# A change to a kernel

A Trainium2 kernel in raw Bass. Each change is traced through the code before it is run; then its result is given, and at the end why.

## The inputs

From the reference program:

~~~python
D_MODEL = 1024
BATCH = 1
SEQ = 256
DEPTH = 2
N_A_LAYERS = DEPTH // 2
N_B_LAYERS = DEPTH - N_A_LAYERS
N_DENSE = (DEPTH + 1) // 2
N_MOE = DEPTH // 2
HGRN_HEADS = 8
HGRN_HEAD_DIM = D_MODEL // HGRN_HEADS
HGRN_CHUNK = 64
NSA_HEADS = 16
NSA_KV_HEADS = 4
NSA_HPG = NSA_HEADS // NSA_KV_HEADS
NSA_HEAD_DIM = D_MODEL // NSA_HEADS
N_BRANCH = 3
CMP_BLOCK = 32
CMP_STRIDE = 16
CMP_HIDDEN = 256
SLC_BLOCK = 64
SLC_TOP = 16
WINDOW = 512
Q_BLOCK = 128
REL_BUCKETS = 32
REL_MAX_DIST = 2048
FFN_DIM = 2816
N_EXPERTS = 8
TOP_K = 2
EXPERT_DIM = 3584
NORM_EPS = 1e-6
NEG_INF = -1e30
FORCE_BONUS = 1e4
kernel_name = "hybrid_hgrn2_nsa_yoco_moe"
_drawn_inputs = setup_inputs
def setup_inputs(seed: int = 0) -> dict:
    key = jax.random.key(seed)
    ks = jax.random.split(key, 32)
    f32 = jnp.float32
    H, dh, G = NSA_HEADS, NSA_HEAD_DIM, NSA_KV_HEADS
    def nrm(k, shape, fan_in):
        return jax.random.normal(k, shape, f32) * fan_in ** -0.5
    def gain(k, shape):
        return 1.0 + 0.02 * jax.random.normal(k, shape, f32)
    return {
        'x': jax.random.normal(ks[0], (BATCH, SEQ, D_MODEL), f32),
        'norm_mix_g': gain(ks[1], (DEPTH, D_MODEL)),
        'norm_ffn_g': gain(ks[2], (DEPTH, D_MODEL)),
        'a_w_in': nrm(ks[3], (N_A_LAYERS, D_MODEL, 4 * D_MODEL), D_MODEL),
        'a_w_out': nrm(ks[4], (N_A_LAYERS, D_MODEL, D_MODEL), D_MODEL),
        'a_onorm_g': gain(ks[5], (N_A_LAYERS, HGRN_HEAD_DIM)),
        'lb_param': 0.1 * jax.random.normal(ks[6], (DEPTH, D_MODEL), f32),
        'kv_norm_g': gain(ks[7], (D_MODEL,)),
        'w_kv': nrm(ks[8], (D_MODEL, N_BRANCH * 2 * G * dh), D_MODEL),
        'k_norm_g': gain(ks[9], (N_BRANCH, dh)),
        'cmp_pos_k': 0.02 * jax.random.normal(ks[10], (CMP_BLOCK, dh), f32),
        'cmp_w1_k': nrm(ks[11], (CMP_BLOCK * dh, CMP_HIDDEN), CMP_BLOCK * dh),
        'cmp_w2_k': nrm(ks[12], (CMP_HIDDEN, dh), CMP_HIDDEN),
        'cmp_pos_v': 0.02 * jax.random.normal(ks[13], (CMP_BLOCK, dh), f32),
        'cmp_w1_v': nrm(ks[14], (CMP_BLOCK * dh, CMP_HIDDEN), CMP_BLOCK * dh),
        'cmp_w2_v': nrm(ks[15], (CMP_HIDDEN, dh), CMP_HIDDEN),
        'b_w_in': nrm(ks[16], (N_B_LAYERS, D_MODEL, H * dh + N_BRANCH * H), D_MODEL),
        'b_w_out': nrm(ks[17], (N_B_LAYERS, H * dh, D_MODEL), H * dh),
        'b_qnorm_g': gain(ks[18], (N_B_LAYERS, dh)),
        'rel_bias': 0.2 * jax.random.normal(ks[19], (REL_BUCKETS, H), f32),
        'ffn_w_gu': nrm(ks[20], (N_DENSE, D_MODEL, 2 * FFN_DIM), D_MODEL),
        'ffn_w_down': nrm(ks[21], (N_DENSE, FFN_DIM, D_MODEL), FFN_DIM),
        'moe_router': nrm(ks[22], (N_MOE, D_MODEL, N_EXPERTS), D_MODEL),
        'moe_w_gu': nrm(ks[23], (N_MOE, N_EXPERTS, D_MODEL, 2 * EXPERT_DIM), D_MODEL),
        'moe_w_down': nrm(ks[24], (N_MOE, N_EXPERTS, EXPERT_DIM, D_MODEL), EXPERT_DIM),
    }
def setup_inputs(seed=0):
    import zlib
    import numpy as np
    out = dict(_drawn_inputs(seed))
    spreads = {}
    factors = {'kv_norm_g': 5.87,
     'k_norm_g': 4.062,
     'cmp_pos_k': 22.76,
     'cmp_pos_v': 35.645,
     'b_qnorm_g': 3.703}
    for name, (base, spread) in spreads.items():
        noise = np.random.default_rng([zlib.crc32(name.encode()), seed]).standard_normal(out[name].shape)
        drawn = base * np.exp(spread * noise) if base else spread * noise
        out[name] = __import__('jax').numpy.asarray(drawn.astype(out[name].dtype))
    for name, factor in factors.items():
        out[name] = (out[name] * factor).astype(out[name].dtype)
    return out
~~~

## The kernel

This version passes the check below. Parts that the changes do not touch are left out, as marked.

~~~python
import math
from contextlib import ExitStack
import numpy as np
import concourse.bass as bass
from concourse import mybir
F32 = mybir.dt.float32
F32R = mybir.dt.float32r
I32 = mybir.dt.int32
U32 = mybir.dt.uint32
ALU = mybir.AluOpType
ACT = mybir.ActivationFunctionType
AX = mybir.AxisListType
P = 128
D = 1024
KC = D // P
T = 256
TT = T // P
BANKS = 8
RING, SLOT = 6, 2048
PAIRS = 3
HEADS_A = 8
CH = 32
NCH = T // CH
MID = CH // 2 - 1
FFN = 2816
FK = FFN // P
HB, G, HP, DH = 16, 4, 4, 64
ORDER = tuple(reversed(range(TT)))
CMP, STRIDE, HID = 32, 16, 256
NCMP = T // STRIDE - 1
# ... lines 31 to 33 left out
E, ED = 8, 3584
EK = ED // P
TILE = 96
# ... lines 37 to 65 stand in the diff
    d = np.maximum(dist, 0)
    exact = BUCKETS // 2
# ... lines 68 to 88 left out
    at, out = 0, {}
# ... lines 90 to 99 left out
ROW_MIX, ROW_FFN, ROW_KV, ROW_LB = 0, 2 * KC, 4 * KC, 5 * KC
ROW_O, ROW_Q, ROW_K, ROW_POS = 7 * KC, 7 * KC + 1, 7 * KC + 2, 7 * KC + 5
ROWS = ROW_POS + 2 * CMP * DH // P
# ... lines 103 to 106 left out
def job_table():
# ... lines 108 to 123 left out
    for tt in range(TT):
        for a in range(2):
            job(("A", tt, a))
    for tt in range(TT):
        for a in range(2):
            job(("KH", tt, a))
    for tt in range(TT):
# ... lines 131 to 166 left out
    for tt in ORDER:
# ... lines 168 to 182 left out
    for n in range(2):
        job(("gather", n), 6 + n)
    base, turns = list(used), {}
    def inner(name, bank):
# ... lines 187 to 200 stand in the diff
    names = [(n, b) for n in ("f", "i", "g", "q", "mixA") for b in range(4)]
    for j in range(FFN // 256 + 1):
        if j < FFN // 256:
            names += [("ga", j), ("up", j)]
# ... lines 205 to 219 left out
def trunk(nc, ins, out):
    J, JBASE, JTURN, JPER = job_table()
    HALVES, RAW, RAW_BASE, PAIR, PAIR_BASE = stream_table()
    CPOS, CWIDTH = layout(constants())
    ctx = ExitStack()
    with ctx:
        def sb(name, shape, dt=F32):
            return ctx.enter_context(nc.sbuf_tensor(name, shape, dt))
# ... lines 228 to 233 stand in the diff
            pass
        x_hi = sb("x_hi", [P, KC * T], F32R)
        x_lo = sb("x_lo", [P, KC * T], F32R)
        with nc.sbuf_tensor("silu_g", [P, KC, T], F32) as silu_g:
            pass
        hid = sb("hid", [P, 2, 2, 512], F32R)
        hT = sb("hT", [P, KC, T])
        xn = sb("xn", [P, KC, T])
        const = sb("const", [P, CWIDTH])
        cols = sb("cols", [P, ROWS])
        rstd = sb("rstd", [P, T])
# ... lines 245 to 250 stand in the diff
        arena = sb("arena", [P, AR])
        ps = ctx.enter_context(nc.psum_tensor("ps", [P, BANKS, 512], F32))
        scratch = nc.dram_tensor("bias_rows", (P, HB, T + P), F32, kind="Internal")
        rows_set = ctx.enter_context(nc.semaphore("rows_set"))
        item_rows = nc.dram_tensor("item_rows", (E + 2 * T // TILE, TILE, D), F32, kind="Internal")
        def K(name):
            at, n = CPOS[name]
            return const[:, at:at + n]
        def area(at, *shape, parts=P):
            n = int(np.prod(shape))
            assert at + n <= AR, (at, n)
            v = arena[0:parts, at:at + n]
            if len(shape) == 1:
                return v
            letters = "abcd"[:len(shape)]
            return v.rearrange(f"p ({' '.join(letters)}) -> p {' '.join(letters)}",
                               **{x: s for x, s in zip(letters[1:], shape[1:])})
# ... lines 268 to 314 left out
        RS = area(7360, TT * HB, 2)
# ... lines 316 to 331 stand in the diff
        first_row, second_row = area(7472, E), area(7480, E)
# ... lines 333 to 351 left out
        bank_full = [sem(f"bank_full{b}") for b in range(BANKS)]
        bank_free = [sem(f"bank_free{b}") for b in range(BANKS)]
        slot_ready = [sem(f"slot_ready{s}") for s in range(RING)]
# ... lines 355 to 357 left out
        rows_loaded, small_loaded = sem("rows_loaded"), sem("small_loaded")
        onehot_loaded, ones_row = sem("onehot_loaded"), sem("ones_row")
        eps_set = sem("eps_set")
        hi_ready = [sem(f"hi_ready{m}") for m in range(PAIRS)]
        lo_ready = [sem(f"lo_ready{m}") for m in range(PAIRS)]
        half_used, w1_used = sem("half_used"), sem("w1_used")
        x_hi_ready, x_lo_ready, hid_hi, hid_lo = sem("x_hi_ready"), sem("x_lo_ready"), sem("hid_hi"), sem("hid_lo")
# ... lines 365 to 378 left out
        keys_zero = sem("keys_zero")
        xkv_ready, shifted, keys_copied, rc_ready = sem("xkv_ready"), sem("shifted"), sem("keys_copied"), sem("rc_ready")
        gelu_ready, sq_b, rs_b, norm_b, gates_ready = [sem(n) for n in ("gelu_ready", "sq_b", "rs_b", "norm_b", "gates_ready")]
        pc_shift, pc_exp, pc_ready = sem("pc_shift"), sem("pc_exp"), sem("pc_ready")
        row_max, exp_done, weight_ready, p_ready, pv_done = [sem(n) for n in ("row_max", "exp_done", "weight_ready", "p_ready", "pv_done")]
        top_diff, top_exp, top_sig, mask_ready = sem("top_diff"), sem("top_exp"), sem("top_sig"), sem("mask_ready")
        router_scaled, tok_squared, tok_rstd_ready = sem("router_scaled"), sem("tok_squared"), sem("tok_rstd_ready")
# ... lines 386 to 392 stand in the diff
            if k:
# ... lines 394 to 399 left out
        def evacuated(eng, job):
            b, k = J[job]
            eng.wait_ge(bank_free[b], k + 1)
# ... lines 403 to 409 left out
        DN_ALONE = FFN // 256 - 1
# ... lines 411 to 414 left out
        SPLIT = [n for n in HALVES if n in PAIR]
        PAIR_USER = {m: [n for n in SPLIT if PAIR[n][0] == m] for m in range(PAIRS)}
        def make_hi(eng, name):
            src = raw_arrived(eng, name)
# ... lines 419 to 432 left out
        FIRST_FREE = sorted(range(PAIRS), key=lambda m: SPLIT.index(PAIR_USER[m][-1]))
        def users_done(eng, m):
            halves_used(eng, PAIR_USER[m][-1])
        def pair_ready(eng, name):
# ... lines 437 to 472 stand in the diff
            b, k = JTURN[name]
            return b, JBASE[b] + k + i * JPER[b]
        def state_read(eng, c):
            if (c + 1) % (NCH // TT) == 0:
                filled(eng, ("O", c // (NCH // TT), 1))
            else:
                eng.wait_ge(state_used, sum(x % (NCH // TT) != NCH // TT - 1 for x in range(1, c + 1)))
# ... lines 480 to 488 left out
        def _(sp):
# ... lines 490 to 504 left out
            def small_loads():
# ... lines 506 to 512 left out
                for half in range(2):
                    for at, src in ((ROW_Q, ins["b_qnorm_g"]), (ROW_K, ins["k_norm_g"])):
                        n = src.shape[0]
                        sp.dma_start(rows[at:at + n, DH * half:DH * half + DH], src).then_inc(rows_loaded, 16)
                row_load(ROW_POS, ins["cmp_pos_k"].rearrange("(a b) d -> a (b d)", b=2))
                row_load(ROW_POS + CMP // 2, ins["cmp_pos_v"].rearrange("(a b) d -> a (b d)", b=2))
                sp.dma_start(w_router[:, :, :], ins["moe_router"][0].rearrange("(k p) e -> p k e", p=P)).then_inc(small_loaded, 16)
                sp.dma_start(w_gate[:, :, :], ins["b_w_in"][0].rearrange("(k p) n -> p k n", p=P)[:, :, D:D + 3 * HB]).then_inc(small_loaded, 16)
                for s, n in enumerate(("cmp_w2_k", "cmp_w2_v")):
# ... lines 522 to 527 stand in the diff
                    small_loads()
                if n >= RING:
                    old = HALVES[n - RING]
                    slot_read(old)
                kind, c = name
# ... lines 533 to 538 left out
                elif kind in ("ga", "up"):
                    at = (FFN if kind == "up" else 0) + 256 * c
# ... lines 541 to 543 left out
                elif kind in ("kv0", "k", "v"):
                    at = 512 * c + (256 if kind == "v" else 0) if kind != "kv0" else 256 * c
# ... lines 546 to 548 left out
                elif kind == "w1":
                    w1 = ins["cmp_w1_k" if c < 2 else "cmp_w1_v"].rearrange("(a k p) n -> a p k n", a=2, p=P)
                    sp.dma_start(by_cols, w1[c % 2]).then_inc(slot_ready[s], 16)
                else:
                    sp.dma_start(by_cols, columns(w_out_b, 256 * c, 256)).then_inc(slot_ready[s], 16)
            evacuated(sp, ("down", 3))
            for n in range(E + 2 * T // TILE):
# ... lines 556 to 583 stand in the diff
            sp.wait_ge(routed, 1)
            n_items = sp.value_load(route[0:1, ITEMS:ITEMS + 1], min_val=E, max_val=ITEMS - 1)
            with sp.If(n_items > E):
# ... lines 587 to 595 stand in the diff
            sp.wait_ge(stored, 16 * TT)
        @block.gpsimd
        def _(pool):
# ... lines 599 to 624 left out
                pool.tensor_tensor(xn[:, 0:2, :], xn[:, 0:2, :], xn[:, 2:4, :], ALU.add).then_inc(squares_added, 1)
# ... lines 626 to 632 stand in the diff
            pool.wait_ge(router_scaled, 1)
            mix_gain = cols[:, ROW_MIX + KC:ROW_MIX + 2 * KC]
            pool.tensor_tensor(w_gate[:, :, :], w_gate[:, :, :], mix_gain.unsqueeze(2).to_broadcast([P, KC, 3 * HB]), ALU.mult).then_inc(gate_folded, 1)
# ... lines 636 to 644 left out
            for s in range(2):
                evacuated(pool, ("kv0", s))
                for par in range(2):
                    for gp in range(2):
                        dst = X2[DH * par:DH * par + DH, s, :, :].rearrange("p (j r) t -> p r j t", r=2)[:, gp, :, 0:T - par]
                        src = raw0[DH * gp:DH * gp + DH, 2 * s:2 * s + 2, par:T]
                        pool.dma_start(dst, src).then_inc(shifted, 16)
            low, high = slice(0, DH), slice(DH, P)
# ... lines 653 to 726 left out
            pool.tensor_tensor(tw[:, :, 2:3], tw[:, :, 2:3], tw_gap, ALU.subtract).then_inc(row_index, 1)
            pool.memset(spare, 0.0).then_inc(rows_free, 1)
            pool.wait_ge(rows_free, 1)
# ... lines 730 to 745 stand in the diff
                    pool.indirect_dma_start(picked_rows[tt][a], None, everything,
                                            bass.IndirectOffsetOnAxis(row_at[:, tt, a:a + 1], 0)).then_inc(rows_back[2 * tt + a], 16)
            with pool.Fori(0, n_before_last) as i:
                load_rows(i, item_rows.ap()[bass.ds(i + 1, 1)])
# ... lines 750 to 761 left out
        def _(act):
# ... lines 763 to 993 left out
            for half in range(2):
                if half:
                    heads_out(act, 3)
                for b in (2 * half, 2 * half + 1):
                    for n in (half, half + 2):
                        evacuated(act, ("OT", n))
                    x_hi_of((slice(512 * b, 512 * b + 512), OT[:, 2 * b:2 * b + 2, :].rearrange("p c t -> p (c t)")))
            refill_after(make_hi, act, ("mixB", 0))
            def token_squares(n):
                k = filled(act, ("htok", n))
# ... lines 1004 to 1017 stand in the diff
            act.wait_ge(tok_part_ready, 1)
            for tt in range(TT):
                act.activation(tok_rstd[:, tt:tt + 1], tok_ssq[:, 1, tt:tt + 1], ACT.Ln, bias=tok_part[:, tt:tt + 1], scale=1.0 / D).then_inc(act_step, 1)
            steps[0] += TT
            act.wait_ge(act_step, steps[0])
            act.activation(tok_rstd, tok_rstd, ACT.Exp, scale=-0.5).then_inc(tok_rstd_ready, 1)
# ... lines 1024 to 1073 stand in the diff
            def link(ins_):
# ... lines 1075 to 1077 left out
            dve.memset(eps[:, :], EPS).then_inc(eps_set, 1)
# ... lines 1079 to 1190 left out
            def residual(name):
                for b in range(4):
                    k = filled(dve, (name, b))
                    v = hT[:, 2 * b:2 * b + 2, :]
# ... lines 1195 to 1202 stand in the diff
                for b in range(4):
# ... lines 1204 to 1352 left out
            pv_release(dve, len(units) - 3)
# ... lines 1354 to 1365 stand in the diff
            for tt in range(TT):
# ... lines 1367 to 1386 left out
            dve.tensor_tensor(tw[:, :, 0:1], tw[:, :, 0:1], tok_rstd.unsqueeze(2), ALU.mult).then_inc(top_diff, 1)
            link(dve.memset(flag[:, 0:E], 1.0))
            for n in range(1, TURNS):
                link(dve.tensor_scalar(flag[:, E * n:E * n + E], cnt, float(TILE * n), None, ALU.is_gt))
            link(dve.tensor_tensor_scan(incl, K("ones")[:, 0:TURNS * E], flag, 0.0, ALU.mult, ALU.add))
# ... lines 1392 to 1401 stand in the diff
            dve.wait_ge(top_sig, 1)
            dve.tensor_tensor(tw[:, :, 2:3], tw[:, :, 0:1], tw[:, :, 1:2], ALU.mult).then_inc(top_sig, 1)
            for n in range(4):
                evacuated(dve, ("htok", n))
# ... lines 1406 to 1436 stand in the diff
                    dve.wait_ge(rows_back[2 * tt + a], 16)
# ... lines 1438 to 1446 left out
        def _(pe):
            ident, ones, halves = K("ident"), K("ones"), K("halves")
            def mm(o, w, x, start, stop, **kw):
                return pe.matmul(o, w, x, start=start, stop=stop, **kw)
# ... lines 1451 to 1550 left out
            for tt in range(TT):
# ... lines 1552 to 1558 left out
                for c in range(per):
# ... lines 1560 to 1568 left out
                    if gc >= 1:
                        for a in range(2):
                            evacuated(pe, ("U", gc - 1, a))
                        for h in range(HEADS_A):
                            b = banks[h // 4]
                            at = P * (h % 4) + CH * c
# ... lines 1575 to 1580 left out
            for b4 in range(4):
                pe.wait_ge(osq_ready, 4)
# ... lines 1583 to 1589 stand in the diff
                pe.wait_ge(hid_lo, j + 1)
                for k in range(2):
                    first, final = j == 0 and k == 0, j == FFN // 256 - 1 and k == 1
# ... lines 1593 to 1764 left out
            mm(ps[:, b, 2 * E:3 * E], ones, mask[:, 1, :], False, True, skip_group_check=True).then_inc(bank_full[b], 1)
            def gather(n):
                b = 6 + n
# ... lines 1768 to 1774 stand in the diff
                evacuated(pe, ("htok", n))
                evacuated(pe, ("htok", n + 2))
                free_bank(pe, ("gather", n))
                gather(n)
            pe.wait_ge(counted, 1)
            n_items = pe.value_load(route[0:1, ITEMS:ITEMS + 1], min_val=E, max_val=ITEMS - 1)
            with pe.Fori(0, n_items) as i:
                def free(name):
# ... lines 1783 to 1868 stand in the diff
    import concourse.bacc as _bacc
# ... lines 1870 to 1872 left out
    arrays, ins = {}, {}
# ... lines 1874 to 1876 left out
    for name, a in given.items():
        arrays[f"in_{name}"] = a
        ins[name] = nc.dram_tensor(f"in_{name}", a.shape, _mybir.dt.from_np(a.dtype), kind="ExternalInput").ap()
# ... lines 1880 to 1883 left out
~~~

## The check

Each version is built for the chip and then run in the instruction-level simulator with its race detector on. The run must end, and the outputs must be finite and agree with the reference within bounds. A version can fail by a data race, a semaphore race, a deadlock, NaN or inf, wrong values, a read of memory that it has not written, or a refusal by the build. The simulator fills memory that was never written with NaN and refuses most reads of bytes that still belong to an earlier tile.

## Change 1, to the kernel above

~~~diff
--- before.py
+++ after.py
@@ -37,29 +37,23 @@
 TURNS = -(-T // TILE)
 ITEMS = 16
 assert E + 2 * T // TILE < ITEMS and TURNS == 3
-WIDE = 1024
-WIDTHS = [WIDE] * (ED // WIDE) + [ED % WIDE]
-TILES = len(WIDTHS)
-BANKS_OF = [w // 512 for w in WIDTHS]
-GU_CHUNKS = [w * KC // SLOT for w in WIDTHS]
-DN_CHUNKS = [w * D // P // SLOT for w in WIDTHS]
-LAST = TILES - 1
-assert WIDTHS[LAST] == 512
-def tile_chunks(kind, j):
-    return [(kind, j, q) for q in range((DN_CHUNKS if kind == "dn" else GU_CHUNKS)[j])]
-ITEM = tile_chunks("gate", 0) + tile_chunks("up", 0)
-for _j in range(1, LAST):
-    ITEM += tile_chunks("gate", _j) + tile_chunks("dn", _j - 1) + tile_chunks("up", _j)
-ITEM += tile_chunks("gate", LAST) + tile_chunks("up", LAST) + tile_chunks("dn", LAST - 1) + tile_chunks("dn", LAST)
+GROUPS = TILE // 32
+WIDE = 1792
+TILES = ED // WIDE
+QUARTER = WIDE // 4
+ROWS_DN = WIDE // P
+PIECE = D // 4
+PIECES = WIDE // PIECE
+assert WIDE * TILES == ED and PIECE * PIECES == WIDE and ROWS_DN * D == KC * WIDE
+DEEP = 12
+def tile_chunks(kind, j, qs=range(KC)):
+    return [(kind, j, q) for q in qs]
+ITEM = tile_chunks("gate", 0) + tile_chunks("up", 0) + tile_chunks("gate", 1) + tile_chunks("dn", 0, range(KC // 2))
+ITEM += tile_chunks("up", 1) + tile_chunks("dn", 0, range(KC // 2, KC)) + tile_chunks("dn", 1)
 PER_ITEM = len(ITEM)
-HIDDEN = sum(BANKS_OF)
-TURN_AT = {("gate", j + 1, 1): j for j in range(LAST - 1)}
-TURN_AT[("gate", LAST, 1)] = LAST - 1
-TURN_AT[("dn", LAST - 1, 1)] = LAST
-GATHER_AT = {("dn", LAST - 1, 2): 0, ("dn", LAST - 1, 3): 1}
 LAG = 4
 KEPT = 6
-assert PER_ITEM % RING == 0 and PER_ITEM % PAIRS == 0
+assert PER_ITEM % DEEP == 0
 EPS = 1e-6
 HTOK = (4, 5, 0, 1)
 def bucket(dist):
@@ -187,14 +181,11 @@
         turns[name] = (bank, used[bank] - base[bank])
         used[bank] += 1
     for j in range(TILES):
-        for n in range(BANKS_OF[j]):
-            inner(("gate", j, n), n)
-            inner(("up", j, n), 2 + n)
-            inner(("hT", j, n), 6 + n if j < LAST else 7)
+        for a in range(GROUPS):
+            inner(("gate", j, a), a)
+            inner(("up", j, a), GROUPS + a)
     for b in range(2):
-        inner(("y", b), 4 + b)
-    for n in range(2):
-        inner(("gather", n), 6 + n)
+        inner(("y", b), 6 + b)
     per = [used[b] - base[b] for b in range(BANKS)]
     return jobs, base, turns, per
 def stream_table():
@@ -228,6 +219,8 @@
         def sem(name):
             return ctx.enter_context(nc.semaphore(name))
         ring = sb("ring", [P, RING, SLOT])
+        with nc.sbuf_tensor("more", [P, 2 * PAIRS, SLOT], F32) as more:
+            pass
         w_hi = sb("w_hi", [P, PAIRS, SLOT], F32R)
         w_lo = sb("w_lo", [P, PAIRS, SLOT], F32R)
         with nc.sbuf_tensor("between", [P, 2, KC * T], F32) as between:
@@ -245,6 +238,7 @@
         eps = sb("eps", [P, 1])
         w_router = sb("w_router", [P, KC, E])
         w_gate = sb("w_gate", [P, KC, 3 * HB])
+        x_gain = sb("x_gain", [P, KC])
         w2 = sb("w2", [P, 2, 2, 2, DH])
         tb = sb("tb", [BUCKETS + 1, HB])
         AR = 15500
@@ -316,16 +310,14 @@
         RW = area(7424, TT * HB, 2)
         PCT = area(7488, TT, 2, P, parts=ROWS_C)
         acc = area(2048, TT, D)
-        x_rows, item_x = area(0, TT, D), area(8000, D, parts=TILE)
+        x_rows, item_x = area(0, TT, D), area(8000, GROUPS, PIECE)
         squares = area(4096, 4, 512)
         tok_ssq, tok_rstd, tok_part = area(11122, 2, TT), area(11126, TT), area(11128, TT)
-        xg_hi = x_hi[:, 0:KC * TILE].rearrange("p (c t) -> p c t", c=KC)
-        xg_lo = x_lo[:, 0:KC * TILE].rearrange("p (c t) -> p c t", c=KC)
-        HM = area(4096, WIDE, parts=TILE)
-        SU = area(5120, WIDE, parts=TILE)
-        hid_wide = [hid[:, part, :, :].rearrange("p b n -> p (b n)") for part in range(2)]
-        hid_last = [v[:, KC * TILE:KC * TILE + 4 * TILE] for v in (x_hi, x_lo)]
-        yt = area(6144, D, parts=TILE)
+        XT = area(8768, GROUPS, KC, 32)
+        SU = area(4096, GROUPS, QUARTER)
+        HT = [between[:, j, 0:GROUPS * QUARTER].rearrange("p (a b t) -> p a b t", a=GROUPS, t=32) for j in range(TILES)]
+        yt = area(6144, GROUPS, PIECE)
+        x_mark = area(7536, 1)
         sel = area(7168, TT, TILE)
         picked_rows = [[area(11400 + 2048 * a + D * tt, D) for a in range(2)] for tt in range(TT)]
         at_row, row_hit = area(7424, TT, E), area(7440, TT, 2, E)
@@ -386,7 +378,9 @@
         tok_part_ready = sem("tok_part_ready")
         counted, routed = sem("counted"), sem("routed")
         row_index, rows_kept, rows_free, x_scattered, rows_back, combined = sem("row_index"), sem("rows_kept"), sem("rows_free"), sem("x_scattered"), [sem(f"rows_back{n}") for n in range(2 * TT)], sem("combined")
-        sel_ready, xg_hi_ready, x_rows_ready, item_x_in = [sem(n) for n in ("sel_ready", "xg_hi_ready", "x_rows_ready", "item_x_in")]
+        sel_ready, x_ready, x_rows_ready, item_x_in = [sem(n) for n in ("sel_ready", "x_ready", "x_rows_ready", "item_x_in")]
+        more_ready = [sem(f"more_ready{s}") for s in range(DEEP - RING)]
+        chunk_used, hidden_turned, x_turned = sem("chunk_used"), sem("hidden_turned"), sem("x_turned")
         stored = sem("stored")
         def free_bank(eng, job):
             b, k = J[job]
@@ -437,36 +431,26 @@
             m, k = PAIR[name]
             eng.wait_ge(lo_ready[m], k + 1)
             return w_hi[:, m, :], w_lo[:, m, :]
-        def item_arrived(eng, m, i):
-            eng.wait_ge(slot_ready[m % RING], 16 * (RAW_BASE[m % RING] + m // RING + 1) + i * (16 * PER_ITEM // RING))
-        def pair_count(m, i):
-            return PAIR_BASE[m % PAIRS] + m // PAIRS + i * (PER_ITEM // PAIRS)
-        FILLS = {}
-        for m, (kind, j, half) in enumerate(ITEM):
-            if half == GU_CHUNKS[j] - 1 and kind != "dn":
-                FILLS[m] = (kind, j, BANKS_OF[j] - 1)
+        def chunk_slot(m):
+            s = m % DEEP
+            if s < RING:
+                return ring[:, s, 0:WIDE], slot_ready[s], RAW_BASE[s]
+            s -= RING
+            return more[:, FIRST_FREE[s // 2] + PAIRS * (s % 2), 0:WIDE], more_ready[s], 0
+        def chunk_arrived(eng, m, i):
+            v, ready, before = chunk_slot(m)
+            eng.wait_ge(ready, 16 * (before + m // DEEP + 1) + i * (16 * PER_ITEM // DEEP))
+            return v
+        CHUNK_AT = {name: m for m, name in enumerate(ITEM)}
+        FILLS = {m: (kind, j, GROUPS - 1) for m, (kind, j, q) in enumerate(ITEM) if kind != "dn" and q == KC - 1}
         FILLS[PER_ITEM - 1] = ("y", 1)
         ALONE = [m for m in range(PER_ITEM) if m not in FILLS]
-        def item_half_used(eng, m, i):
+        def item_chunk_used(eng, m, i):
             if m in FILLS:
                 b, n = bank_count(FILLS[m], i)
                 eng.wait_ge(bank_full[b], n + 1)
             else:
-                eng.wait_ge(half_used, DN_ALONE + ALONE.index(m) + 1 + i * len(ALONE))
-        def item_hi(eng, m, i):
-            item_arrived(eng, m, i)
-            eng.activation(w_hi[:, m % PAIRS, :], ring[:, m % RING, :], ACT.Copy).then_inc(hi_ready[m % PAIRS], 1)
-        def item_lo(eng, m, i):
-            eng.wait_ge(hi_ready[m % PAIRS], pair_count(m, i) + 1)
-            eng.tensor_tensor(w_lo[:, m % PAIRS, :], ring[:, m % RING, :], w_hi[:, m % PAIRS, :].bitcast(F32),
-                              ALU.subtract).then_inc(lo_ready[m % PAIRS], 1)
-        def item_refill_hi(eng, m, i):
-            item_half_used(eng, m, i)
-            n = m + PAIRS
-            item_hi(eng, n % PER_ITEM, i + n // PER_ITEM)
-        def item_refill_lo(eng, m, i):
-            n = m + PAIRS
-            item_lo(eng, n % PER_ITEM, i + n // PER_ITEM)
+                eng.wait_ge(chunk_used, ALONE.index(m) + 1 + i * len(ALONE))
         def kept(eng, i):
             eng.wait_ge(rows_free, i + 1)
         def bank_count(name, i):
@@ -522,6 +506,7 @@
                     for twice in range(2):
                         sp.dma_start(w2[:, s, :, twice, :], ins[n].rearrange("(k p) d -> p k d", p=P)).then_inc(small_loaded, 16)
                 sp.dma_start(tb[0:BUCKETS, :], ins["rel_bias"]).then_inc(small_loaded, 16)
+                sp.dma_start(x_gain[:, :], ins["norm_ffn_g"][1].rearrange("(p k) -> p k", k=KC)).then_inc(small_loaded, 16)
             for n, name in enumerate(HALVES):
                 s, _k = RAW[name]
                 if n == PAIRS:
@@ -556,28 +541,27 @@
                 sp.dma_start(item_rows.ap()[n], hT[0:TILE, 0:KC // 2, :].rearrange("p c t -> p (c t)")).then_inc(rows_set, 16)
             e_gu, e_down = ins["moe_w_gu"][0], ins["moe_w_down"][0]
             def load_item(i, e, slot_free):
-                w_gu = e_gu[bass.ds(e, 1)].rearrange("o (k p) n -> p (o k) n", p=P)
-                w_dn = e_down[bass.ds(e, 1)].rearrange("o (c k p) n -> p (o c) k n", p=P, k=2)
-                for m, (kind, j, half) in enumerate(ITEM):
-                    s = m % RING
+                w_gu = e_gu[bass.ds(e, 1)].rearrange("o (p k) n -> p (o k) n", p=P)
+                w_dn = e_down[bass.ds(e, 1)].rearrange("o (j p r) d -> p (o j) (r d)", j=TILES, p=P)
+                for m, (kind, j, q) in enumerate(ITEM):
+                    v, ready, _before = chunk_slot(m)
                     slot_free(m, i)
                     if kind == "dn":
-                        sp.dma_start(ring[:, s, :].rearrange("p (k n) -> p k n", k=2),
-                                     w_dn[:, DN_CHUNKS[0] * j + half, :, :]).then_inc(slot_ready[s], 16)
+                        sp.dma_start(v, w_dn[:, j, WIDE * q:WIDE * q + WIDE]).then_inc(ready, 16)
                     else:
                         at = (ED if kind == "up" else 0) + WIDE * j
-                        n = SLOT // WIDTHS[j]
-                        sp.dma_start(ring[:, s, :].rearrange("p (k n) -> p k n", k=n),
-                                     w_gu[:, n * half:n * half + n, at:at + WIDTHS[j]]).then_inc(slot_ready[s], 16)
+                        sp.dma_start(v, w_gu[:, q, at:at + WIDE]).then_inc(ready, 16)
             def after_dense(m, i):
                 if m < RING:
                     old = [n for n in HALVES if RAW[n][0] == m][-1]
                     slot_read(old)
+                elif m < DEEP:
+                    users_done(sp, FIRST_FREE[(m - RING) // 2])
                 else:
-                    sp.wait_ge(lo_ready[(m - RING) % PAIRS], pair_count(m - RING, 0) + 1)
+                    item_chunk_used(sp, m - DEEP, 0)
             def after_item(m, i):
-                n, i = (m - RING, i) if m >= RING else (m - RING + PER_ITEM, i - 1)
-                sp.wait_ge(lo_ready[n % PAIRS], pair_count(n, i) + 1)
+                n, i = (m - DEEP, i) if m >= DEEP else (m - DEEP + PER_ITEM, i - 1)
+                item_chunk_used(sp, n, i)
             load_item(0, 0, after_dense)
             with sp.Fori(1, E) as i:
                 load_item(i, i, after_item)
@@ -587,9 +571,6 @@
                 with sp.Fori(E, n_items) as i:
                     e = sp.value_load(route[0:1, bass.ds(i, 1)], min_val=0, max_val=E - 1)
                     load_item(i, e, after_item)
-            for m in range(PAIRS):
-                after_item(m, n_items)
-                sp.dma_start(ring[:, m, 0:16], e_gu[0, 0:P, 0:16]).then_inc(slot_ready[m], 16)
             for tt in range(TT):
                 sp.wait_ge(combined, tt + 1)
                 sp.dma_start(out[0, P * tt:P * tt + P, :], acc[:, tt, :]).then_inc(stored, 16)
@@ -626,7 +607,7 @@
             evacuated(pool, ("mixA", 3))
             pool.dma_start(OH, ins["bias_onehot"]).then_inc(onehot_loaded, 16)
             add_squares(1)
-            pool.wait_ge(small_loaded, 16 * 7)
+            pool.wait_ge(small_loaded, 16 * 8)
             evacuated(pool, ("rows", 1))
             moe_gain = cols[:, ROW_FFN + KC:ROW_FFN + 2 * KC]
             pool.tensor_tensor(w_router[:, :, :], w_router[:, :, :], moe_gain.unsqueeze(2).to_broadcast([P, KC, E]), ALU.mult).then_inc(router_scaled, 1)
@@ -730,16 +711,19 @@
             n_before_last = pool.value_load(route[0:1, ITEMS + 1:ITEMS + 2], min_val=E - 1, max_val=E + 2 * T // TILE - 1)
             pool.wait_ge(x_scattered, 16 * 2 * TT)
             def load_rows(i, src):
-                for n in range(2):
-                    b, k = bank_count(("gather", n), i - 1)
-                    pool.wait_ge(bank_full[b], k + 1)
-                pool.dma_start(item_x, src.rearrange("o p d -> p (o d)")).then_inc(item_x_in, 16)
+                pool.wait_ge(x_ready, i + 1)
+                for n in range(4):
+                    pool.dma_start(item_x[32 * n:32 * n + 32, :, :],
+                                   src[:, :, PIECE * n:PIECE * n + PIECE].rearrange("o (a t) d -> t (o a) d", t=32)).then_inc(item_x_in, 16)
             def keep_rows(i):
                 for n in range(2):
                     b, k = bank_count(("y", n), i)
                     pool.wait_ge(bank_free[b], k + 1)
-                pool.dma_start(item_rows.ap()[bass.ds(i, 1)].rearrange("o p d -> p (o d)"), yt).then_inc(rows_kept, 16)
-                pool.wait_ge(rows_kept, i * 16 + 16)
+                rows_i = item_rows.ap()[bass.ds(i, 1)]
+                for n in range(4):
+                    pool.dma_start(rows_i[:, :, PIECE * n:PIECE * n + PIECE].rearrange("o (a t) d -> t (o a) d", t=32),
+                                   yt[32 * n:32 * n + 32, :, :]).then_inc(rows_kept, 16)
+                pool.wait_ge(rows_kept, i * 64 + 64)
                 pool.tensor_tensor(spare, spare, spare, ALU.add).then_inc(rows_free, 1)
             def rows_again(a):
                 for tt in range(TT):
@@ -1004,14 +988,9 @@
                 act.activation(squares[:, n, :], ps[:, k, :], ACT.Square, accum_out=tok_ssq[:, n % 2, n // 2:n // 2 + 1]).then_inc(tok_squared, 1)
             def tokens_copied(n):
                 act.activation(acc[:, n // 2, 512 * (n % 2):512 * (n % 2) + 512], ps[:, HTOK[n], :], ACT.Copy).then_inc(bank_free[HTOK[n]], 1)
-            for m in FIRST_FREE[0:2]:
-                users_done(act, m)
-                item_hi(act, m, 0)
             for n in (0, 2):
                 token_squares(n)
                 tokens_copied(n)
-            users_done(act, FIRST_FREE[2])
-            item_hi(act, FIRST_FREE[2], 0)
             for n in (1, 3):
                 token_squares(n)
             act.wait_ge(tok_squared, 4)
@@ -1024,50 +1003,33 @@
             tokens_copied(3)
             act.wait_ge(top_diff, 1)
             act.activation(tw[:, :, 0:1], tw[:, :, 0:1], ACT.Exp, scale=-1.0).then_inc(top_exp, 1)
-            def gathered_hi(n):
-                for c in range(4):
-                    at = ROW_FFN + KC + 4 * n + c
-                    last = act.activation(xg_hi[:, 4 * n + c, :], ps[:, 6 + n, TILE * c:TILE * c + TILE], ACT.Copy, scale=cols[:, at:at + 1])
-                last.then_inc(xg_hi_ready, 1)
+            act.wait_ge(small_loaded, 16 * 8)
             for n in range(2):
                 filled(act, ("gather", n))
-                gathered_hi(n)
+                for m in range(4):
+                    c = 4 * n + m
+                    last = act.activation(XT[:, :, c, :], ps[:, 6 + n, TILE * m:TILE * m + TILE].rearrange("p (a t) -> p a t", a=GROUPS),
+                                          ACT.Copy, scale=x_gain[:, c:c + 1])
+                last.then_inc(bank_free[6 + n], 1)
+            act.activation(x_mark, eps[:, :], ACT.Copy).then_inc(x_ready, 1)
             act.preload_act_table_set("silu_and_others")
             act.wait_ge(counted, 1)
             n_items = act.value_load(route[0:1, ITEMS:ITEMS + 1], min_val=E, max_val=ITEMS - 1)
             with act.Fori(0, n_items) as i:
-                def hidden_hi(j):
-                    for n in range(BANKS_OF[j]):
-                        b, k = bank_count(("hT", j, n), i)
+                for j in range(TILES):
+                    if j:
+                        act.wait_ge(hidden_turned, i * TILES + j)
+                    for a in range(GROUPS):
+                        b, k = bank_count(("gate", j, a), i)
                         act.wait_ge(bank_full[b], k + 1)
-                        dst = hid_wide[0][:, 4 * TILE * n:4 * TILE * n + 4 * TILE] if j < LAST else hid_last[0]
-                        act.activation(dst, ps[:, b, 0:4 * TILE], ACT.Copy).then_inc(hid_hi, 1)
-                for m, (kind, j, half) in enumerate(ITEM):
-                    if m == PER_ITEM - 1:
-                        for n in range(2):
-                            b, k = bank_count(("y", n), i)
-                            act.wait_ge(bank_full[b], k + 1)
-                            if n == 0:
-                                kept(act, i)
-                            act.activation(yt[:, 512 * n:512 * n + 512], ps[0:TILE, b, :], ACT.Copy).then_inc(bank_free[b], 1)
-                    item_refill_hi(act, m, i)
-                    if kind == "gate" and half == GU_CHUNKS[j] - 1:
-                        for n in range(BANKS_OF[j]):
-                            b, k = bank_count(("gate", j, n), i)
-                            act.wait_ge(bank_full[b], k + 1)
-                            if j:
-                                bu, ku = bank_count(("up", j - 1, n), i)
-                            else:
-                                bu, ku = bank_count(("up", max(t for t in range(TILES) if BANKS_OF[t] > n), n), i - 1)
-                            act.wait_ge(bank_free[bu], ku + 1)
-                            act.activation(SU[:, 512 * n:512 * n + 512], ps[0:TILE, b, :], ACT.Silu).then_inc(bank_free[b], 1)
-                    if ITEM[m] in TURN_AT:
-                        hidden_hi(TURN_AT[ITEM[m]])
-                    if ITEM[m] in GATHER_AT:
-                        n = GATHER_AT[ITEM[m]]
-                        b, k = bank_count(("gather", n), i)
-                        act.wait_ge(bank_full[b], k + 1)
-                        gathered_hi(n)
+                        act.activation(SU[:, a, :], ps[:, b, 0:QUARTER], ACT.Silu).then_inc(bank_free[b], 1)
+                for n in range(2):
+                    b, k = bank_count(("y", n), i)
+                    act.wait_ge(bank_full[b], k + 1)
+                    if n == 0:
+                        kept(act, i)
+                    groups = slice(0, 2) if n == 0 else slice(2, GROUPS)
+                    act.activation(yt[:, groups, :], ps[:, b, 0:PIECE * (2 - n)].rearrange("p (a d) -> p a d", d=PIECE), ACT.Copy).then_inc(bank_free[b], 1)
         @block.vector
         def _(dve):
             steps = [0]
@@ -1195,8 +1157,6 @@
                     dve.tensor_tensor(v, v, ps[:, k, :].rearrange("p (c t) -> p c t", c=2), ALU.add).then_inc(bank_free[k], 1)
                     if (name, b) in PAIR and (name, b) != ("mixA", 3):
                         refill(make_lo, dve, (name, b))
-                    if name == "mixB" and b in (1, 2):
-                        item_lo(dve, FIRST_FREE[b - 1], 0)
                     if name == "mixB" and b == 2:
                         dve.wait_ge(tok_squared, 2)
                         dve.tensor_scalar(tok_part, tok_ssq[:, 0, :], 1.0 / D, EPS, ALU.mult, ALU.add).then_inc(tok_part_ready, 1)
@@ -1354,12 +1314,6 @@
             input_lo(OT)
             dve.wait_ge(rows_set, 16 * (E + 2 * T // TILE))
             residual("mixB")
-            def gathered_lo(n):
-                for c in range(4):
-                    at = ROW_FFN + KC + 4 * n + c
-                    last = dve.scalar_tensor_tensor(xg_lo[:, 4 * n + c, :], ps[:, 6 + n, TILE * c:TILE * c + TILE], cols[:, at:at + 1],
-                                                    xg_hi[:, 4 * n + c, :].bitcast(F32), ALU.mult, ALU.subtract)
-                last.then_inc(bank_free[6 + n], 1)
             k = filled(dve, ("logits",))
             dve.tensor_copy(lg, ps[:, k, 0:TT * E].rearrange("p (a e) -> p a e", a=TT)).then_inc(bank_free[k], 1)
             evacuated(dve, ("logits",))
@@ -1392,10 +1346,6 @@
             link(dve.tensor_scalar(cnt[:, 0:1], incl[:, TURNS * E - 1:TURNS * E], -1.0, None, ALU.add))
             dve.tensor_copy(route[:, ITEMS + 1:ITEMS + 2], cnt[:, 0:1])
             dve.tensor_copy(route[:, ITEMS:ITEMS + 1], incl[:, TURNS * E - 1:TURNS * E]).then_inc(counted, 1)
-            item_lo(dve, FIRST_FREE[2], 0)
-            for n in range(2):
-                dve.wait_ge(xg_hi_ready, n + 1)
-                gathered_lo(n)
             dve.wait_ge(top_exp, 1)
             link(dve.tensor_scalar(tw[:, :, 1:2], tw[:, :, 0:1], 1.0, None, ALU.add))
             dve.reciprocal(tw[:, :, 1:2], tw[:, :, 1:2]).then_inc(top_sig, 1)
@@ -1406,31 +1356,24 @@
             dve.wait_ge(counted, 1)
             n_items = dve.value_load(route[0:1, ITEMS:ITEMS + 1], min_val=E, max_val=ITEMS - 1)
             with dve.Fori(0, n_items) as i:
-                def hidden_lo(j):
-                    for n in range(BANKS_OF[j]):
-                        b, k = bank_count(("hT", j, n), i)
-                        dve.wait_ge(hid_hi, FFN // 256 + i * HIDDEN + sum(BANKS_OF[:j]) + n + 1)
-                        dst, hi = (v[:, 4 * TILE * n:4 * TILE * n + 4 * TILE] for v in (hid_wide[1], hid_wide[0])) if j < LAST else (hid_last[1], hid_last[0])
-                        dve.tensor_tensor(dst, ps[:, b, 0:4 * TILE], hi.bitcast(F32), ALU.subtract).then_inc(bank_free[b], 1)
-                def hidden_product(j):
-                    for n in range(BANKS_OF[j]):
-                        b, k = bank_count(("gate", j, n), i)
+                for j in range(TILES):
+                    for a in range(GROUPS):
+                        b, k = bank_count(("gate", j, a), i)
                         dve.wait_ge(bank_free[b], k + 1)
-                        b, k = bank_count(("up", j, n), i)
+                        b, k = bank_count(("up", j, a), i)
                         dve.wait_ge(bank_full[b], k + 1)
-                        bh, kh = bank_count(("hT", j - 1, n), i) if j else bank_count(("hT", LAST, 0), i - 1)
-                        dve.wait_ge(bank_full[bh], kh + 1)
-                        dve.tensor_tensor(HM[:, 512 * n:512 * n + 512], SU[:, 512 * n:512 * n + 512], ps[0:TILE, b, :], ALU.mult).then_inc(bank_free[b], 1)
-                for m, (kind, j, half) in enumerate(ITEM):
-                    if kind == "up" and half == GU_CHUNKS[j] - 1:
-                        hidden_product(j)
-                    item_refill_lo(dve, m, i)
-                    if ITEM[m] in TURN_AT:
-                        hidden_lo(TURN_AT[ITEM[m]])
-                    if ITEM[m] in GATHER_AT:
-                        n = GATHER_AT[ITEM[m]]
-                        dve.wait_ge(xg_hi_ready, 2 * i + n + 3)
-                        gathered_lo(n)
+                        dve.tensor_tensor(SU[:, a, :], SU[:, a, :], ps[:, b, 0:QUARTER], ALU.mult).then_inc(bank_free[b], 1)
+                    for a in range(GROUPS):
+                        b, k = bank_count(("up", j, a), i)
+                        dve.wait_ge(bank_free[b], k + 1)
+                        last = dve.transpose(HT[j][:, a, :, :], SU[:, a, :].rearrange("p (f b) -> p b f", f=32))
+                    last.then_inc(hidden_turned, 1)
+                dve.wait_ge(item_x_in, i * 64 + 64)
+                for a in range(GROUPS):
+                    last = dve.transpose(XT[:, a, :, :], item_x[:, a, :].rearrange("p (f c) -> p c f", f=32))
+                last.then_inc(x_turned, 1)
+                dve.wait_ge(x_turned, i + 1)
+                dve.tensor_tensor(XT, XT, x_gain[:, :].unsqueeze(1).unsqueeze(3).to_broadcast([P, GROUPS, KC, 32]), ALU.mult).then_inc(x_ready, 1)
             dve.wait_ge(row_index, 2)
             for a in range(2):
                 for tt in range(TT):
@@ -1583,7 +1526,7 @@
                 b = free_bank(pe, ("osum", b4))
                 mm(ps[:, b, :].rearrange("p (h a t) -> p h a t", h=2, a=TT), ones, OSQ.rearrange("p a h t -> p h a t")[:, 2 * b4:2 * b4 + 2], True, True).then_inc(bank_full[b], 1)
             dense("mixA")
-            pe.wait_ge(small_loaded, 16 * 7)
+            pe.wait_ge(small_loaded, 16 * 8)
             pe.wait_ge(ones_row, 1)
             def down(j):
                 pair = pair_ready(pe, ("dn", j))
@@ -1768,7 +1711,7 @@
                 for m in range(4):
                     d = 4 * n + m
                     for tt in range(TT):
-                        last = mm(ps[:, b, TILE * m:TILE * m + TILE], acc[:, tt, P * d:P * d + P], sel[:, tt, :], tt == 0, tt == TT - 1)
+                        last = mm(ps[:, b, TILE * m:TILE * m + TILE], acc[:, tt, :].rearrange("p (f c) -> p c f", c=KC)[:, d, :], sel[:, tt, :], tt == 0, tt == TT - 1)
                 last.then_inc(bank_full[b], 1)
             pe.wait_ge(sel_ready, 2)
             for n in range(2):
@@ -1783,86 +1726,44 @@
                     b, k = bank_count(name, i)
                     pe.wait_ge(bank_free[b], k)
                     return b
-                def out_of_psum(name):
-                    b, k = bank_count(name, i)
-                    pe.wait_ge(bank_free[b], k + 1)
-                def high(m):
-                    pe.wait_ge(hi_ready[m % PAIRS], pair_count(m, i) + 1)
-                    return w_hi[:, m % PAIRS, :]
-                def low(m):
-                    pe.wait_ge(lo_ready[m % PAIRS], pair_count(m, i) + 1)
-                    return w_lo[:, m % PAIRS, :]
-                for n in range(2):
-                    pe.wait_ge(bank_free[6 + n], JBASE[6 + n] + i * JPER[6 + n])
-                def turned_hidden(j):
-                    for n in range(BANKS_OF[j]):
-                        out_of_psum(("up", j, n))
-                        b = free(("hT", j, n))
-                        for c in range(4):
-                            at = 512 * n + P * c
-                            last = pe.transpose(ps[:, b, TILE * c:TILE * c + TILE], HM[:, at:at + P], ident[0:TILE, 0:TILE])
-                        last.then_inc(bank_full[b], 1)
-                def down_chunk(m, j, q):
-                    wh = high(m)
+                def input_chunk(m, kind, j, c):
+                    w = chunk_arrived(pe, m, i)
+                    for a in range(GROUPS):
+                        b = free((kind, j, a)) if c == 0 else JTURN[(kind, j, a)][0]
+                        for n in range(4):
+                            last = mm(ps[32 * n:32 * n + 32, b, 0:QUARTER], XT[:, a, c, :], w[:, QUARTER * n:QUARTER * n + QUARTER],
+                                      c == 0, c == KC - 1)
+                        if c == KC - 1:
+                            last.then_inc(bank_full[b], 1)
+                    if m not in FILLS:
+                        last.then_inc(chunk_used, 1)
+                def down_row(j, r):
+                    first, final = j == 0 and r == 0, j == TILES - 1 and r == ROWS_DN - 1
+                    for a in range(GROUPS):
+                        b = JTURN[("y", a // 2)][0]
+                        if first and a % 2 == 0:
+                            free(("y", a // 2))
+                        at = PIECE * (a % 2)
+                        for n in range(4):
+                            q, piece = divmod(4 * r + n, PIECES)
+                            w = chunk_slot(CHUNK_AT[("dn", j, q)])[0]
+                            last = mm(ps[32 * n:32 * n + 32, b, at:at + PIECE], HT[j][:, a, r, :], w[:, PIECE * piece:PIECE * piece + PIECE],
+                                      first and a % 2 == 0, final, skip_group_check=True)
+                        if final and a:
+                            last.then_inc(bank_full[b], 1)
+                    if not final and any((4 * r + n) % PIECES == PIECES - 1 for n in range(4)):
+                        last.then_inc(chunk_used, 1)
+                pe.wait_ge(x_ready, i + 1)
+                for m, (kind, j, q) in enumerate(ITEM):
+                    if kind != "dn":
+                        input_chunk(m, kind, j, q)
+                        continue
                     if q == 0:
-                        for n in range(BANKS_OF[j]):
-                            out_of_psum(("hT", j, n))
-                        if j == 0:
-                            for n in range(2):
-                                free(("y", n))
-                    hidden = hid_wide if j < LAST else hid_last
-                    for c in (2 * q, 2 * q + 1):
-                        for part in range(2):
-                            for n in range(2):
-                                b = JTURN[("y", n)][0]
-                                at = D * (c % 2) + 512 * n
-                                mm(ps[0:TILE, b, :], hidden[part][:, TILE * c:TILE * c + TILE], wh[:, at:at + 512],
-                                   j == 0 and c == 0 and part == 0, False)
-                    wl = low(m)
-                    for c in (2 * q, 2 * q + 1):
-                        for n in range(2):
-                            b = JTURN[("y", n)][0]
-                            at = D * (c % 2) + 512 * n
-                            final = j == LAST and c == 4 * BANKS_OF[j] - 1
-                            last = mm(ps[0:TILE, b, :], hidden[0][:, TILE * c:TILE * c + TILE], wl[:, at:at + 512], False, final)
-                            if final:
-                                last.then_inc(bank_full[b], 1)
-                    return last
-                def input_chunk(m, kind, j, q):
-                    wh = high(m)
-                    banks = [free((kind, j, n)) if q == 0 else JTURN[(kind, j, n)][0] for n in range(BANKS_OF[j])]
-                    width, ks = WIDTHS[j], SLOT // WIDTHS[j]
-                    for k in range(ks):
-                        for part, x in enumerate((xg_hi, xg_lo)):
-                            for n, b in enumerate(banks):
-                                mm(ps[0:TILE, b, :], x[:, ks * q + k, :], wh[:, width * k + 512 * n:width * k + 512 * n + 512],
-                                   q == 0 and k == 0 and part == 0, False)
-                    wl = low(m)
-                    for k in range(ks):
-                        for n, b in enumerate(banks):
-                            final = q == GU_CHUNKS[j] - 1 and k == ks - 1
-                            last = mm(ps[0:TILE, b, :], xg_hi[:, ks * q + k, :], wl[:, width * k + 512 * n:width * k + 512 * n + 512], False, final)
-                            if final:
-                                last.then_inc(bank_full[b], 1)
-                    return last
-                for m, (kind, j, half) in enumerate(ITEM):
-                    if kind == "dn":
-                        last = down_chunk(m, j, half)
-                    else:
-                        last = input_chunk(m, kind, j, half)
-                    if m in ALONE:
-                        last.then_inc(half_used, 1)
-                    if ITEM[m] in TURN_AT:
-                        turned_hidden(TURN_AT[ITEM[m]])
-                    if ITEM[m] in GATHER_AT:
-                        n = GATHER_AT[ITEM[m]]
-                        if n == 0:
-                            pe.wait_ge(item_x_in, i * 16 + 16)
-                        b = free(("gather", n))
-                        for c in range(4):
-                            at = P * (4 * n + c)
-                            last = pe.transpose(ps[:, b, TILE * c:TILE * c + TILE], item_x[:, at:at + P], ident[0:TILE, 0:TILE])
-                        last.then_inc(bank_full[b], 1)
+                        pe.wait_ge(hidden_turned, i * TILES + j + 1)
+                    chunk_arrived(pe, m, i)
+                    for r in range(ROWS_DN):
+                        if (4 * r + 3) // PIECES == q:
+                            down_row(j, r)
 _OUT = (1, T, D)
 def kernel(**inputs):
     import numpy as _np
~~~

### Trace

1. Hunks in order.
 - Constants: GROUPS=3, WIDE=1792, TILES=2, QUARTER=448, ROWS_DN=14, PIECE=256, PIECES=7, DEEP=12, and a new ITEM.
 - Job table: gate in banks 0-2, up in 3-5, y in 6-7. The hT and gather turns go.
 - Buffers: `more` over w_hi/w_lo, `x_gain`, `XT`, `SU`, `HT` over x_hi/x_lo, `yt`, `item_x`, `x_mark`.
 - Semaphores: `x_ready`, `more_ready`, `chunk_used`, `hidden_turned`, `x_turned`.
 - Helpers: `chunk_slot`, `chunk_arrived`, `item_chunk_used` replace the hi/lo splitting.
 - SP: x_gain load, new chunk loads, tail refills removed.
 - Pool: small_loaded 8, load_rows and keep_rows in four DMAs each.
 - ACT: gather into XT, Silu, y copy. DVE: product, 32x32 transposes, next input.
 - PE: strided gather weights, column-tiled fp32 matmuls.

2. Constants. 1792*2=3584, 256*7=1792, and 14*1024=8*1792=14336. ITEM has 8+8+8+4+8+4+8=48 entries and 48%12=0, so the asserts hold.

3. Do the overlays line up? `more` is six 2048-float slots placed where w_hi and w_lo, three slots each, are allocated next. Index FIRST_FREE[s//2] is a hi slot and +PAIRS is its lo slot. `after_dense` for m=6,7 waits `users_done(sp, FIRST_FREE[0])`, for 8,9 FIRST_FREE[1], for 10,11 FIRST_FREE[2]. Each slot waits for its own pair's last user.

4. Ring counts. A slot is filled 4 times per item, and the wait is 16*(before+m//12+1)+64*i. Item 0, m=0: before+1 fills. m=47: slot 11, fourth fill, 64. Item 1, m=11: 16+64=80. These agree. `after_item` for m=0 uses n=36 of i-1, and m=12 uses n=0 of i.

5. Can chunk_used be raised out of ALONE order? The doubt is a down row spanning two chunks, since rows take 4 pieces and chunks 7. Chunk 0 ends at piece 6, in row 1, which runs under q=1. Chunk 1 ends at 13, row 3, under q=2. Chunk 2 ends at 20, row 5, under q=3. Chunk 3 ends at 27, row 6, and 27//7=3, so it also runs under q=3. All four increments therefore precede up 1, as ITEM requires. Chunks 4-7 repeat the pattern in rows 7-13. For j=1 the last row is `final`, gives no chunk_used, and FILLS[47]=("y",1) covers it. Input chunks give 28 increments, dn 15, total 43 = 48-5. No instruction gets both increments.

6. PSUM groups. An input chunk writes ps[32n:32n+32, b, 0:448], with `c == 0` starting each quadrant once. In y bank 6, group a=0 starts in all four quadrants first; a=1 then writes columns 256-511 without start. The Trainium skill's PSUM page says a first_mm clears the bank's bits over the written quadrant, so a=1 meets clear bits and overwrites, then accumulates. a=2 starts alone in bank 7. K is always 128, so only column tiles differ, and that page lets different column tiles use one bank. Output starts 0/32/64/96 are legal tile positions.

7. Bank counts. gate and up take two turns per bank per item, y one. `free(("y", n))` waits for the base, which includes the gather job; ACT now raises `bank_free[6 + n]` after its four copies. y0 is signalled at a=1 and y1 at a=2, each once per item.

8. Indices. The gather takes columns 8f+c of acc, giving XT[f,a,c,t]; w_gu is "(p k)", feature 8p+k, and x_gain uses the same order. For later items item_x[32n+t,a,8f+c] holds token 32a+t, feature 256n+8f+c; the transpose puts it on partition 32n+f, block c, position t. That equals 8(32n+f)+c. Hidden: SU column 14f+b in quarter n is feature 448n+14f+b, which lands on partition 32n+f, row b, that is 14p+b. w_dn "(j p r)" matches. Piece 4r+n is row r, output columns 256n onward; yt and its store use that same map.

9. Is SU overwritten too early? ACT at j=1 waits `hidden_turned` 2i+1. At j=0 of item i+1 there is no such wait, but ACT first waited for y of item i, and PE waited `hidden_turned` 2i+2 before dn 1. The order holds. DVE waits the up bank's bank_free, raised by its own product, before transposing, so the same-engine read is guarded.

10. Is HT or XT rewritten under PE? HT[0] in item i+1 follows up 0 being full there, after all dn of item i; matmuls complete in order. XT is rewritten after all three up-1 banks are full, and dn never reads XT. x_ready: ACT gives 1, DVE gives i+2. Could DVE's increment come before ACT's? DVE waits for banks PE fills after `x_ready` 1, so it cannot.

11. item_x and yt. Pool's load i waits `x_ready` i+1, after DVE read the previous rows. Four DMAs make 64, and DVE waits 64i+64. The last item needs one load after the loop; that is in left-out lines, which already served PE's former per-item wait. rows_kept is 64i+64, with rows_free after it; ACT's `kept` guards yt.

12. small_loaded: 2+4+1+1=8, and both printed waits for 7 become 8. DVE reads x_gain behind up-bank counts from PE, which waited for 8. ACT's added wait is for 8 too; other waits, if any, are not printed.

13. Does anything cycle? PE: gate 0, up 0, gate 1 (needs Silu 0), dn 0 (hidden 1), up 1 (needs product 0), the rest of dn 0, then dn 1. SP runs up to 12 chunks ahead, and a row needs at most two chunks at once. The removed tail DMAs fed ACT's look-ahead, which is gone too. No cycle appears.

14. Legality. DVE transposes in 32x32 blocks with both sizes multiples of 32: 14*32 and 8*32. The gain multiply has three free dimensions. Weights and inputs are all F32 views. Space grows by one [P,8] tensor; the const width is not printed, so no total can be formed. XT ends at 9536, and x_mark is at 7536; left-out areas there are not visible.

15. Weighing. No printed line gives a fault. The riskiest access is DVE's overwrite of XT for the next item, closed by `b, k = bank_count(("up", j, a), i)` with `dve.wait_ge(bank_full[b], k + 1)` at j=1. The remaining doubt is the unseen arena areas and small_loaded waits. The forecast is a pass.

Verdict before the run: it passes the check (chance of passing: 77 in 100).

### Result

The version failed with a data race.

~~~text
RaceCondition: Single-core race (core 0)
READ(arena) without proper synchronization with prior op WRITE(arena) which is Activation instruction #355, but this READ is only synchronized with Activation instructions through #354.
Prior Instruction I-2337 : ACT Activation out=[dt.float32@arena_set+3584:[[15500, 128], [1, 512]]] in=[dt.float32@ps_set+512:[[4096, 128], [1, 512]], 0, 1, 0] func=ActivationFunctionType.Copy  update:S[bank_free1]++1
Current Instruction I-7988 :  PE Matmult out=[dt.float32@ps_set+3072:[[4096, 128], [1, 96]]] in=[dt.float32@arena_set+7264:[[15500, 128], [1, 96]], dt.float32@arena_set+3072:[[15500, 128], [8, 128]]] start_tensor_calc=False stop_tensor_calc=True tile_size=(128, 128) tile_position=(0, 0) 
~~~

## Trying a fix

The message names ACT's Copy from PSUM bank 1 (`ps_set+512`) into arena+3584 as the write and a PE matmul into bank 6 reading arena+3072 with step 8 as the read. `HTOK[3]` is 1, and 2048+1024+512=3584, so the write is `tokens_copied(3)`, the upper half of acc for tt=1. The read is `gather(0)`, m=0, tt=1. It used to take 128 adjacent columns, so htok 0 and 2 covered gather 0, and 1 and 3 covered gather 1. The rewritten matmul line takes columns 8f+c, which span both halves, while the loop still waits only for htok 0 and 2 before `gather(0)`. A repair must have each of the four copies finished before the first gather reads it. Waiting in PE keeps the new feature order, which `w_gu` and `x_gain` need. The gather for n=1 is already covered.

~~~diff
--- before.py
+++ after.py
@@ -1715,7 +1715,7 @@
                 last.then_inc(bank_full[b], 1)
             pe.wait_ge(sel_ready, 2)
+            for n in range(4):
+                evacuated(pe, ("htok", n))
             for n in range(2):
-                evacuated(pe, ("htok", n))
-                evacuated(pe, ("htok", n + 2))
                 free_bank(pe, ("gather", n))
                 gather(n)
~~~

PE now waits on the bank_free counts of all four token copies, so both halves of acc are complete for both values of tt before either gather. ACT issues `tokens_copied(3)` before it waits for any gather, and the second gather already needed that copy, so no cycle is added. No count or space changes. The remaining risk is a fault hidden behind this one, likeliest in the arena areas in left-out lines or the column-tiled item matmuls. Chance of passing: 80 in 100.

The patched version passed the check.

The run confirms that the four waits close the race and that no second fault shows in the check; the patched version was not run on a chip. The patch cures the fault and keeps the strided feature order. It orders slightly more than the race requires: the first matmul of `gather(0)`, m=0 at tt=0, needs only htok 0 and 1, yet now waits for 2 and 3 too. The waits for tt=1 could instead stand inside `gather`, before its first tt=1 matmul; since tt is the inner loop, only that one matmul could then start earlier. The copy that frees htok 1's bank is not in the printed lines, so that it needs nothing from `gather(0)` rests on the run.

## Why change 1 failed

A read must be synchronized with every earlier write of its bytes, in this kernel by a wait; the rule comes from the code and the message. The overview page of the Trainium skill says that engines run independently and that unsynchronized access to the same memory is a real hazard, so a chip can read stale columns too; not run.

The trace in hindsight. Step 8 has the indices right but stops short. It states "The gather takes columns 8f+c of acc" and checks that the columns pair with `w_gu` and `x_gain`. It never asks who writes columns 512–1023 before `gather(0)`. Step 7 looked at the gather only for its bank counts. No step quoted PE's `evacuated(pe, ("htok", n))` and `evacuated(pe, ("htok", n + 2))`, though they stand in the printed kernel directly below the lines of that hunk.

The print was enough to find it: `tokens_copied` writes `acc[:, n // 2, 512 * (n % 2):...]`, and 8f+c reaches 512 at f=64. ACT issues `tokens_copied(3)` after `tokens_copied` of 0 and 2, so their counts cannot imply it.

Step 15's "No printed line gives a fault" is therefore false, and it named the wrong riskiest access: the later overwrite of XT was guarded, and the strided read of acc was not.

To carry over. When a change turns a contiguous slice into a strided view of the same buffer, recompute which producers' pieces each read now spans, and compare that set with the waits in front of it.
